# A change to a kernel

A Trainium2 kernel in raw Bass. Each change is traced through the code before it is run; then its result is given, and at the end why.

## The inputs

From the reference program:

~~~python
D_MODEL = 1024
BATCH = 1
SEQ = 256
DEPTH = 1
D_PLE = 256
HEAD_DIM = 64
ROPE_DIM = HEAD_DIM // 4
ROPE_THETA = 500000.0
N_HEADS_A = 8
N_HEADS_B = 8
WIDTH_A = N_HEADS_A * HEAD_DIM
WIDTH_B = N_HEADS_B * HEAD_DIM
N_IDX_HEADS = 8
IDX_DIM = 64
TOPK_MAX = 256
Q_BLOCK = 128
EPS = 1e-6
NEG = -1e30
SPLITS = (WIDTH_A, HEAD_DIM, HEAD_DIM, WIDTH_A,
          N_IDX_HEADS * IDX_DIM, IDX_DIM, N_IDX_HEADS,
          WIDTH_B, WIDTH_B, WIDTH_B, N_HEADS_B, WIDTH_B)
D_IN = sum(SPLITS)
DEPTH_2 = 2
N_MIXERS = 2
MEM_LEN = 256
MEM_HEADS = 4
MEM_WIDTH = MEM_HEADS * HEAD_DIM
TOK_WIDTH = D_MODEL - MEM_WIDTH
MOBA_HEADS = TOK_WIDTH // HEAD_DIM
MOBA_BLOCK = 256
MOBA_TOPK = 3
Q_CHUNK = 128
POOL_WINDOWS = (2, 4, 8, 16)
POOL_GROUPS = len(POOL_WINDOWS)
POOL_GROUP_WIDTH = TOK_WIDTH // POOL_GROUPS
D_FF = 4 * D_MODEL
ROPE_THETA_2 = 10000.0
NEG_2 = -1e30
N_POOL_LAYERS = (DEPTH_2 + 1) // 2
N_MOBA_LAYERS = DEPTH_2 // 2
_drawn_inputs = setup_inputs
def setup_inputs(seed=0):
    out = dict(first_inputs(seed))
    for name, value in second_inputs(seed + 1).items():
        if name != "x":
            out[name + "_2"] = value
    return out
def setup_inputs(seed=0):
    import zlib
    import numpy as np
    out = dict(_drawn_inputs(seed))
    spreads = {}
    factors = {'g_post': 4.299,
     'g_ple': 4.56,
     'g_mem_2': 8.0,
     'moba_q_gain_2': 8.0,
     'moba_k_gain_2': 8.0,
     'mem_q_gain_2': 8.0,
     'mem_k_gain_2': 8.0}
    for name, (base, spread) in spreads.items():
        noise = np.random.default_rng([zlib.crc32(name.encode()), seed]).standard_normal(out[name].shape)
        drawn = base * np.exp(spread * noise) if base else spread * noise
        out[name] = __import__('jax').numpy.asarray(drawn.astype(out[name].dtype))
    for name, factor in factors.items():
        out[name] = (out[name] * factor).astype(out[name].dtype)
    return out
~~~

## The kernel

This version passes the check below. Parts that the changes do not touch are left out, as marked.

~~~python
from contextlib import ExitStack
import numpy as np
import concourse.bass as bass
from concourse import mybir
ALU = mybir.AluOpType
ACT = mybir.ActivationFunctionType
AX = mybir.AxisListType
F32 = mybir.dt.float32
F32R = mybir.dt.float32r
BF16 = mybir.dt.bfloat16
P = 128
S = 256
NT = S // P
D = 1024
KT = D // P
HD = 64
# ... lines 17 to 27 left out
SCALE = HD ** -0.5
# ... lines 29 to 60 left out
N_PAIRS = len(HEADS) // 2
N_IDX = 4
N_GATES = 8
RUN1, RUN2, RUN3 = range(0, 12), range(12, 14), range(14, 22)
def kind_of(n):
    return "idx" if n < N_IDX else HEADS[2 * (n - N_IDX)][0]
def width0(n):
    return S if kind_of(n).startswith("mem") else P
def own_k(n):
    return n in (0, 8) or kind_of(n) in ("fox", "mem0", "mem1", "moba")
# ... lines 71 to 76 left out
READERS = {"in": "av", "merge": "a", "kv": "av", "brb": "v", "bra": "v", "wo": "v", "ple": "a", "gate": "a",
           "pool": "av", "out": "", "moba": "av"}
# ... lines 79 to 89 left out
def fill_of(n):
    def unit_of(first, block, i, ks=range(4)):
        return (first + i, block + i // 2, i % 2, ks)
# ... lines 93 to 128 left out
def build(nc, a, out):
    with ExitStack() as ctx:
        def sb(name, shape, dt=F32):
            return ctx.enter_context(nc.sbuf_tensor(name, shape, dt))
        def sem(name):
            return ctx.enter_context(nc.semaphore(name))
# ... lines 135 to 137 left out
        x = sb("x", [P, NT, D])
        tok = sb("tok", [P, NT, D])
        a_hi = sb("a_hi", [P, KT, S], F32R)
        a_lo = sb("a_lo", [P, KT, S], F32R)
        b_hi = sb("b_hi", [P, KT, S], F32R)
# ... lines 143 to 151 stand in the diff
        mask = sb("mask", [P, P])
        mask_b = sb("mask_b", [P, P], BF16)
        tri = sb("tri", [P, S])
        rope_a = sb("rope_a", [P, 2, NT, 8])
        rope_m = sb("rope_m", [P, 2, NT, 32])
        gain_cols = sb("gain_cols", [P, 60])
        gain_bc = sb("gain_bc", [P, D])
        head_gain = sb("head_gain", [P, 2, HD])
# ... lines 160 to 162 left out
        c_b = sb("c_b", [P, S], BF16)
        pick_b = sb("pick_b", [P, 8], BF16)
        top8 = sb("top8", [P, NT, 8])
        sel_b = sb("sel_b", [P, P + S], BF16)
        wis = sb("wis", [P, NT, 8])
        fgt = sb("fgt", [P, 6, NT, 8])
        mx = sb("mx", [P, N_PAIRS, NT, 2])
        nmx = sb("nmx", [P, N_PAIRS, NT, 2])
        psums = sb("psums", [P, N_PAIRS, NT, 2])
        prec = sb("prec", [P, N_PAIRS, NT, 2])
# ... lines 173 to 180 stand in the diff
        def group_bank(g):
            if g - G_MLP0 in (2, 3) or g - G_MLP1 in (2, 3):
                return bank[g % 2]
            if G_TOK0 <= g < G_MLP0:
                return bank[5 + (g - G_TOK0) % 2]
            return bank[4 + g] if g < 4 else b_tr[g % 2]
        pj = proj[:].rearrange("p (t n) -> p t n", t=NT)
        xf = x[:].rearrange("p t n -> p (t n)")
        score, gate_s, gated, gate_t = xf[:, 0:P + S], xf[:, 384:640], xf[:, 640:896], xf[:, 896:1152]
# ... lines 190 to 219 left out
        consts_made, gains_tr, gains_made = sem("consts_made"), sem("gains_tr"), sem("gains_made")
        sq_done, rstd_done = sem("sq_done"), sem("rstd_done")
        qk_tr, qk_cp, gate_tr, gate_th, gate_cp = (sem(n) for n in ("qk_tr", "qk_cp", "gate_tr", "gate_th", "gate_cp"))
        idx_acc, sel_made, zeros_made, v_made = sem("idx_acc"), sem("sel_made"), sem("zeros_made"), sem("v_made")
        rope_idx, rope_dsa = sem("rope_idx"), sem("rope_dsa")
        f_abs, f_ln, f_log, c_ready, c_made = sem("f_abs"), sem("f_ln"), sem("f_log"), sem("c_ready"), sem("c_made")
        s_ready, max_done, exp_done, p_ready, pt_ready, pt_cp_a, pt_cp_v, pv_done = (sem(n) for n in (
            "s_ready", "max_done", "exp_done", "p_ready", "pt_ready", "pt_cp_a", "pt_cp_v", "pv_done"))
        pair_tmp, pair_hi, pair_lo = sem("pair_tmp"), sem("pair_hi"), sem("pair_lo")
# ... lines 229 to 238 left out
        head_sum, ident_made, head_sq = sem("head_sum"), sem("ident_made"), sem("head_sq")
        act_chain, vec_chain, pool_chain = sem("act_chain"), sem("vec_chain"), sem("pool_chain")
        class Linker:
            def __init__(self, eng, chain):
                self.eng, self.chain, self.n = eng, chain, 0
            def step(self):
                self.n += 1
                return self.chain, 1
            def wait(self):
                self.eng.wait_ge(self.chain, self.n)
            def __call__(self, ins):
                ins.then_inc(*self.step())
                self.wait()
        def pair_cols(pr):
# ... lines 253 to 256 left out
            if kind == "fox":
                return dict(q=h0[:, :, QB + c:QB + c + P], k=h0[:, :, KB + c:KB + c + P],
                            gate=h0[:, :, GB + c:GB + c + P], v=h0[:, :, VB + c:VB + c + P])
            if kind == "dsa":
                return dict(q=h0[:, :, QA + c:QA + c + P], gate=h0[:, :, GA + c:GA + c + P],
                            k=k_twice.rearrange("p t q d -> p t (q d)"), v=v_twice.rearrange("p t q d -> p t (q d)"))
            if kind == "moba":
# ... lines 264 to 270 left out
        def qk_cols(n):
            if kind_of(n) == "idx":
                return dict(q=pj[:, :, QI + P * n:QI + P * n + P], k=k_twice.rearrange("p t q d -> p t (q d)"))
            return pair_cols(n - N_IDX)
        def pair_ktile(pr):
# ... lines 276 to 294 stand in the diff
            if u < U_MERGE:
                c, n = IN_BLOCKS[u // 2]
                return a["w_in"][0].rearrange("(k p) n -> p k n", p=P)[:, 4 * (u % 2):4 * (u % 2) + 4, c:c + n]
            if U_MERGE <= u < U_BR:
                return cut(a["w_merge"][0], u % 2, (u - U_MERGE) // 2)
# ... lines 300 to 320 left out
            if U_OUT1 <= u < U_FF1:
                kts, c = OUT1_KTILES[(u - U_OUT1) // 2], (u - U_OUT1) % 2
                w = a["w_out_2"][1].rearrange("(k p) n -> p k n", p=P)
                return [w[:, kt:kt + 2, c * CB:c * CB + CB] for kt in kts[::2]]
# ... lines 325 to 337 left out
        def gain_of_rows(u):
            for first, lay in ((U_KV0, 0), (U_KV1, 1)):
                if first <= u < first + 2:
                    return GAIN_MEM + 8 * lay + 4 * (u - first)
# ... lines 342 to 344 left out
        def normed_heads(what):
            if what.startswith("memk"):
                v = memkv[:, int(what[4]), :, 0:S]
            elif what.startswith("memq"):
# ... lines 349 to 352 left out
            return v.rearrange("p t (n d) -> p t n d", d=HD)
        block = ctx.enter_context(nc.Block())
# ... lines 355 to 408 left out
        def _(gp):
# ... lines 410 to 437 left out
            def rotate(c0, done):
                v = pj[:, :, c0:c0 + 9 * HD].rearrange("p t (n d) -> p t n d", d=HD)
                x1, x2 = v[:, :, :, 0:8], v[:, :, :, 8:16]
                for t in range(NT):
                    cs, sn = (rope_a[:, q, t, :].unsqueeze(1).to_broadcast([P, 9, 8]) for q in range(2))
                    for q, (src, f) in enumerate(((x1, cs), (x2, sn), (x2, cs), (x1, sn))):
                        gp.tensor_tensor(rope_t[:, q, t], src[:, t], f, ALU.mult).then_inc(*link.step())
                link.wait()
                gp.tensor_tensor(x1, rope_t[:, 0], rope_t[:, 1], ALU.subtract).then_inc(*link.step())
                gp.tensor_tensor(x2, rope_t[:, 2], rope_t[:, 3], ALU.add).then_inc(*link.step())
# ... lines 448 to 450 left out
                for q in range(2):
                    gp.tensor_copy(k_twice[:, :, q, :], pj[:, :, c0 + 8 * HD:c0 + 9 * HD]).then_inc(*link.step())
# ... lines 453 to 459 left out
            for q in range(2):
                gp.tensor_copy(v_twice[:, :, q, :], pj[:, :, VA:VA + HD]).then_inc(v_made, 1)
            gp.wait_ge(pt_ready, 8)
            gp.dma_start(p_tok, a["p"][0, 0].rearrange("(t p) n -> p t n", p=P)).then_inc(p_landed, 16)
            gp.wait_ge(pair_lo, 8)
# ... lines 465 to 490 left out
            def norm_and_rotate(what):
# ... lines 492 to 495 left out
                if w:
                    link(gp.tensor_tensor(scaled, v, head_factor(what), ALU.mult))
                    gp.tensor_tensor(v, scaled, cos, ALU.mult).then_inc(*link.step())
# ... lines 499 to 504 left out
                gp.tensor_tensor(v[:, :, :, 0:h], v[:, :, :, 0:h], by_sin[:, :, :, h:HD], ALU.subtract)\
                  .then_inc(*link.step())
                gp.tensor_tensor(v[:, :, :, h:HD], v[:, :, :, h:HD], by_sin[:, :, :, 0:h], ALU.add)\
                  .then_inc(*link.step())
# ... lines 509 to 532 left out
            for w in range(2):
                for t in range(NT):
                    for c in range(2):
                        for h in (0, HD // 2):
                            gp.tensor_tensor(rot_tab[:, w, t, c, h:h + HD // 2], rope_m[:, c, t, :],
                                             head_gain[:, w, h:h + HD // 2], ALU.mult).then_inc(*link.step())
# ... lines 539 to 549 left out
        def _(act):
            def split(u, slot, land, n):
# ... lines 552 to 555 left out
                if g is None:
                    act.activation(w_hi[:, slot, 0:n], landing[land][:, 0:n], ACT.Copy).then_inc(hi_ready, 1)
# ... lines 558 to 566 left out
            def group(g, dst, k, gain=None):
# ... lines 568 to 572 left out
                else:
                    act.activation(dst[:, k, :], ps[:, 0:S], ACT.Copy, scale=gain_cols[:, gain + k:gain + k + 1])
                    act.activation(dst[:, k + 1, :], ps[:, S:2 * S], ACT.Copy,
                                   scale=gain_cols[:, gain + k + 1:gain + k + 2]).then_inc(tr_hi, 1)
# ... lines 577 to 594 left out
            def scaled(dst, k, r, n=CB):
                act.wait_ge(rstd_done, r + 1)
                act.activation(dst, bank[pair_bank(k)][:, 0:n], ACT.Copy, scale=stat[:, 2, r, 0:1]).then_inc(free_a, 1)
            def evac(k):
# ... lines 599 to 602 left out
                if kind == "merge":
                    c = (k - B_MERGE) * CB
                    for t in range(NT):
                        ins = act.activation(m_sig[:, t, c:c + CB], bank[pair_bank(k) + t][:, :], ACT.Tanh,
                                             scale=stat[:, 3, 0, t:t + 1])
# ... lines 608 to 613 left out
                if kind == "moba":
# ... lines 615 to 634 left out
            def head_squares(what, k):
# ... lines 636 to 639 left out
                act.activation(sq.rearrange("p (t n d) -> p t n d", t=NT, d=HD), normed_heads(what), ACT.Square)\
                   .then_inc(head_sq, 1)
            def last_step(n):
                if n + 1 in RUN3:
                    copy_qk(n + 1)
                exps(n, (0,))
                if n - 2 in RUN3:
                    out_hi(n - 2)
                exps(n, (1,))
# ... lines 649 to 656 left out
                for u, k, half_, ks in fill_of(n):
                    if 3 in ks and u < U_MOBA + 7:
                        unit(u)
                late_unit(n)
            def copy_qk(n):
# ... lines 662 to 692 stand in the diff
                pr = n - N_IDX
                if pr < N_GATES:
                    act.wait_ge(pair_tmp, pr + 1)
# ... lines 696 to 702 stand in the diff
                    act.wait_ge(gate_cp, g)
                act.activation(gate_t[:], b_t[:, 0:S], ACT.Tanh, scale=0.5).then_inc(gate_th, 1)
            def copy_pt(n):
                act.wait_ge(pt_ready, n - N_IDX + 1)
                act.activation(probT[:, 0:2 * S], b_t[:, :], ACT.Copy).then_inc(pt_cp_a, 1)
            def step(run, n):
                if n > run[-1]:
                    for u, k, half_, ks in fill_of(n):
                        if len(ks) == 4:
                            unit(u)
                if n + 1 in run:
                    copy_qk(n + 1)
                if n in run:
                    relus(n) if n < N_IDX else exps(n)
                if gate_at(n) is not None:
                    gate_tanh(gate_at(n))
                if n - 2 in run and n - 2 >= N_IDX:
                    out_hi(n - 2)
                if n <= run[-1]:
                    fill(n)
                if n == 0:
                    act.wait_ge(f_abs, 1)
                    act.activation(fgt[:, 2], fgt[:, 1], ACT.Exp).then_inc(act_chain, 1)
                    act.wait_ge(act_chain, 1)
                    act.activation(fgt[:, 3], fgt[:, 2], ACT.Ln, bias=1.0).then_inc(f_ln, 1)
                if n == 2:
                    act.activation(nmx[:, 0, 0, :], fgt[:, 1, 0, 0:2], ACT.Exp)
                if n - 1 in run and n - 1 >= N_IDX:
                    copy_pt(n - 1)
                late_unit(n)
# ... lines 733 to 735 left out
            act.activation(ident_b[:], ident[:], ACT.Copy).then_inc(ident_made, 1)
            act.wait_ge(gains_made, 1)
            act.wait_ge(half_landed, 16)
            act.activation(w_hi[:, 0, 0:2 * CIN], landing[0][:, 0:2 * CIN], ACT.Copy).then_inc(half_ready, 1)
# ... lines 740 to 742 left out
            act.activation(w_hi[:, 0, 2 * CIN:4 * CIN], landing[0][:, 2 * CIN:4 * CIN], ACT.Copy).then_inc(hi_ready, 1)
# ... lines 744 to 748 left out
            with act.Fori(0, NBLK_LOOP // 2) as i:
                for j in range(4):
# ... lines 751 to 753 left out
                    act.activation(w_hi[:, c % RING, 0:4 * CIN], landing[c % RAW_IN][:, 0:4 * CIN], ACT.Copy)\
                       .then_inc(hi_ready, 1)
                    if j % 2:
                        act.wait_ge(unit_used, i * 4 + (j + 2))
                        act.activation(proj[:, bass.ds((i * 2 + j // 2) * CIN + IN_BLOCKS[0][0], CIN)],
                                       bank[2 * (j // 2)][:, 0:CIN], ACT.Copy, scale=stat[:, 2, 0, 0:1]).then_inc(free_a, 1)
            dense(2 * NBLK_LOOP, NBLK_LOOP, RUN1[0])
            act.wait_ge(half_rstd, 1)
            for n in steps_of(RUN1):
                step(RUN1, n)
# ... lines 764 to 791 left out
            def gate_half(c):
                for t in range(NT):
                    ins = act.activation(m_hi[:, t, c * CB:c * CB + CB], bank[pair_bank(B_GATE + c) + t][:, :], ACT.Tanh,
                                         scale=0.5)
# ... lines 796 to 815 left out
            def mlp(base, lay, r, gx, gain):
                def hidden_relu(used, ups, free):
                    if free is not None:
                        act.wait_ge(ff_lo, free)
                    for f in range(4):
# ... lines 821 to 824 left out
                        act.activation(hidden[:, f, :], b_hid[f][:, 0:S], ACT.Relu).then_inc(ff_relu, 1)
                def hidden_hi(n, used, k=0):
                    act.wait_ge(ff_sq, n)
                    act.wait_ge(unit_used, used)
                    act.activation(b_hi[:, k:k + 4, :], hidden, ACT.Copy).then_inc(ff_hi, 1)
# ... lines 830 to 864 left out
            first, second = RUN2
# ... lines 866 to 914 left out
        def _(dve):
# ... lines 916 to 920 left out
            def split(v):
# ... lines 922 to 932 left out
                dve.tensor_tensor(w_lo[:, v % RING, 0:n], landing[land_slot(v)][:, 0:n],
                                  w_hi[:, v % RING, 0:n].bitcast(F32), ALU.subtract).then_inc(lo_ready, 1)
            def group(g, hi, lo, k, gain=None):
                dve.wait_ge(tr_hi, g + 1)
                ps = group_bank(g)
                if gain is None:
                    dve.tensor_tensor(lo[:, k:k + 2, :], ps[:, :].rearrange("p (k n) -> p k n", k=2),
                                      hi[:, k:k + 2, :].bitcast(F32), ALU.subtract).then_inc(tr_lo, 1)
# ... lines 941 to 975 left out
            def head_squares(what, k):
# ... lines 977 to 988 left out
                dve.tensor_reduce(hstat[:, NORMED.index(what), 0, :], sq.rearrange("p (n d) -> p n d", d=HD),
                                  AX.X, ALU.add).then_inc(head_sum, 1)
# ... lines 991 to 995 left out
            def fill(n):
                for i, (u, k, half_, ks) in enumerate(fill_of(n)):
# ... lines 998 to 1004 left out
                    if i and n - 1 >= N_IDX:
# ... lines 1006 to 1008 left out
                    if i == 0 and n in RUN1 and kind_of(n) == "fox":
                        select_round(2 * (n - N_IDX) + 1)
# ... lines 1011 to 1015 left out
            def add_half(c, b, r=None):
                for t in range(NT):
                    xs = x[:, t, c * CB:c * CB + CB]
                    if r is None:
                        ins = dve.tensor_tensor(xs, xs, bank[b + t][:, :], ALU.add)
                    else:
                        ins = dve.scalar_tensor_tensor(xs, bank[b + t][:, :], stat[:, 3, r, t:t + 1], xs, ALU.mult, ALU.add)
                ins.then_inc(x_half, 1)
            def select_round(n):
# ... lines 1025 to 1034 left out
                if n == TOPK // 8 - 1:
                    link(dve.tensor_scalar(sel_b[:], score[:], TAKEN / 2, NEG, ALU.is_ge, ALU.mult))
                    for c in (0, P + P):
                        ins = dve.tensor_tensor(sel_b[:, c:c + P], sel_b[:, c:c + P], mask_b[:], ALU.min)
                    ins.then_inc(sel_made, 1)
            def add_scores(n):
                for t in range(NT):
                    dve.wait_ge(exp_done, 2 * n + t + 1)
                for h in range(2):
                    for t, c, w in ((0, 0, P), (1, P, S)):
                        src, w_ = prob_of(n, t)[:, h, :], wis[:, t, 2 * n + h:2 * n + h + 1]
                        if n + h == 0:
                            ins = dve.tensor_scalar(score[:, c:c + w], src, w_, None, ALU.mult)
                        else:
                            ins = dve.scalar_tensor_tensor(score[:, c:c + w], src, w_, score[:, c:c + w], ALU.mult, ALU.add)
                    if h == 0:
                        link(ins)
                ins.then_inc(idx_acc, 1)
# ... lines 1053 to 1078 stand in the diff
                dve.wait_ge(pv_done, pr + 1)
# ... lines 1080 to 1086 stand in the diff
                dve.wait_ge(pair_hi, pr + 1)
                if pr < N_GATES:
# ... lines 1089 to 1095 stand in the diff
                    dve.wait_ge(pair_tmp, g)
                dve.scalar_tensor_tensor(gate_s[:], gate_t[:], 1.0, b_t[:, 0:S], ALU.add, ALU.mult).then_inc(gate_cp, 1)
            def copy_pt(n):
                src, dst = second_keys(n)
                dve.wait_ge(pt_ready, n - N_IDX + 1)
                dve.tensor_copy(probT[:, dst], src).then_inc(pt_cp_v, 1)
            def step(run, n):
                done = n - 2 in run and n - 2 >= N_IDX
                if n > run[-1]:
                    for u, k, half_, ks in fill_of(n):
                        if len(ks) == 4:
                            unit(u)
                if n == 3:
                    forget_sums()
                if n in run:
                    add_scores(n) if n < N_IDX else maxima(n)
                if n in run and kind_of(n) == "fox":
                    select_round(2 * (n - N_IDX))
                if done and n - 2 - N_IDX < N_GATES:
                    gate_product(n - 2)
                if n in run and n >= N_IDX:
                    normalise(n)
                if done and n in run:
                    out_lo(n - 2)
                if gate_at(n) is not None:
                    gate_sum(gate_at(n))
                if done and n > run[-1]:
                    out_lo(n - 2)
                for squares_ in SQUARES_AT.get(n, ()):
                    head_squares(*squares_)
                if n == 0:
                    forget_input()
                if n == 2:
                    forget_log()
                fill(n)
                if n - 1 in run and n - 1 >= N_IDX and len(fill_of(n)) == 1:
                    copy_pt(n - 1)
                late_unit(n)
            def last_step(n):
# ... lines 1135 to 1137 left out
                normalise(n, (0,))
                if n - 2 in RUN3:
                    out_lo(n - 2)
                normalise(n, (1,))
# ... lines 1142 to 1150 left out
            def forget_input():
                dve.wait_ge(const_landed, 16 * N_SMALL)
                dve.memset(f_rep, 0.0).then_inc(*link.step())
                link(dve.tensor_tensor(fgt[:, 0], pj[:, :, FB:FB + 8], bias_f[:].unsqueeze(1).to_broadcast([P, NT, 8]),
# ... lines 1155 to 1158 left out
                link(dve.tensor_tensor(pick_b[:], ident[:, 0:8], ident[:, 32:40], ALU.add))
                link(dve.tensor_tensor(pick_b[:], pick_b[:], ident[:, 64:72], ALU.add))
                dve.tensor_copy(mask_b[:], mask[:]).then_inc(consts_made, 1)
                dve.wait_ge(consts_made, 1)
            def forget_log():
                dve.wait_ge(f_ln, 1)
                for q in range(3):
                    ins = dve.tensor_tensor(f_rep[:, :, 32 * q:32 * q + 8], fgt[:, 5], fgt[:, 3], ALU.subtract)
                ins.then_inc(f_log, 1)
            def forget_sums():
                dve.wait_ge(c_ready, 1)
                dve.tensor_copy(gain_cols[:, 8:60], b_t[:, S:S + 52]).then_inc(*link.step())
                link(dve.tensor_scalar(c_rest, b_t[:, 0:S], -1.0 / SCALE, None, ALU.mult))
                dve.tensor_tensor(gain_cols[:, GAIN_HEAD:GAIN_HEAD + 2], gain_cols[:, GAIN_HEAD:GAIN_HEAD + 2],
                                  gain_cols[:, GAIN_HEAD + 2:GAIN_HEAD + 4], ALU.mult).then_inc(*link.step())
                link(dve.tensor_copy(c_b[:], c_rest))
                link(dve.tensor_tensor(c_rest, c_rest, c_b[:], ALU.subtract))
# ... lines 1176 to 1182 stand in the diff
            dve.wait_ge(gains_tr, 1)
            dve.tensor_copy(gain_cols[:, 0:8], b_t[:, 0:8]).then_inc(gains_made, 1)
            dve.wait_ge(gains_made, 1)
            dve.wait_ge(tr_ready, G_H + 1)
            for k in range(2):
                ins = dve.tensor_scalar(a_hi[:, k, :], group_bank(G_H)[:, k * S:k * S + S],
                                        gain_cols[:, GAIN_PRE + k:GAIN_PRE + k + 1], None, ALU.mult)
# ... lines 1190 to 1197 left out
            with dve.Fori(0, NBLK_LOOP // 2) as i:
                for j in range(4):
                    c = j + LOOK
                    dve.wait_ge(hi_ready, i * 4 + (c + 1))
                    dve.tensor_tensor(w_lo[:, c % RING, 0:4 * CIN], landing[c % RAW_IN][:, 0:4 * CIN],
                                      w_hi[:, c % RING, 0:4 * CIN].bitcast(F32), ALU.subtract).then_inc(lo_ready, 1)
                    if j % 2:
                        dve.wait_ge(unit_used, i * 4 + (j + 2))
                        dve.tensor_scalar(proj[:, bass.ds((i * 2 + j // 2) * CIN + (DIN + IN_BLOCKS[0][0]), CIN)],
                                          bank[2 * (j // 2) + 1][:, 0:CIN], stat[:, 2, 0, 1:2], None, ALU.mult)\
# ... lines 1208 to 1212 left out
            for n in steps_of(RUN1):
                step(RUN1, n)
            for c in range(2):
                cols = slice(c * CB, c * CB + CB)
# ... lines 1217 to 1223 left out
                for t in range(NT):
                    ins = dve.scalar_tensor_tensor(tok[:, t, cols], m_sig[:, t, cols], 1.0,
                                                   bank[pair_bank(B_BR + 2 + c) + t][:, :], ALU.add, ALU.mult)
# ... lines 1227 to 1234 left out
            groups(G_MEM, 0, b_hi, b_lo)
            unit(U_WO + 3)
            groups(G_MEM, 2, b_hi, b_lo)
# ... lines 1238 to 1241 left out
            for c in range(2):
                cols = slice(c * CB, c * CB + CB)
                for t in range(NT):
                    ins = dve.scalar_tensor_tensor(m_hi[:, t, cols], bank[pair_bank(B_WO + c) + t][:, :],
# ... lines 1246 to 1285 left out
            def mlp(base, lay, gx, gain):
# ... lines 1287 to 1299 left out
                def chunk(i, peeled):
                    for r in range(4):
# ... lines 1302 to 1304 left out
                        else:
                            dve.wait_ge(hi_ready, i * 4 + (base + c + 1))
                            dve.tensor_tensor(w_lo[:, (base + c) % RING, :], raw[:, (base + c) % RAW, :],
                                              w_hi[:, (base + c) % RING, :].bitcast(F32), ALU.subtract).then_inc(lo_ready, 1)
# ... lines 1309 to 1347 left out
            first, second = RUN2
# ... lines 1349 to 1402 left out
        def _(pe):
            def product(u, slot, hi, lo, k0, banks, first, last, n=CB, kts=4, col=0, used=True, mid=(), ks=None):
                pe.wait_ge(lo_ready, u + 1)
                pitch = n if kts == 4 else D
                for k in ks or range(kts):
# ... lines 1408 to 1410 left out
                    kt = k0[k] if isinstance(k0, tuple) else k0 + k
# ... lines 1412 to 1487 left out
            def qk_parts(n):
                if n:
                    pe.wait_ge(qk_cp, n)
                if n - 3 >= N_IDX:
                    pe.wait_ge(pt_cp_v, n - 3 - N_IDX + 1)
                kind = kind_of(n)
                if kind == "idx":
                    pe.wait_ge(rope_idx, 1)
                if kind == "fox":
                    blocks_read(NBLK_LOOP)
                if kind == "dsa":
                    pe.wait_ge(rope_dsa, 1)
                if kind == "moba":
                    pe.wait_ge(moba_made, 2 * (HEADS[2 * (n - N_IDX)][1] // 4) + 2)
                if kind[:3] == "mem":
# ... lines 1503 to 1505 left out
                for i, what in enumerate(("q", "k") if own_k(n) else ("q",)):
                    for t in range(NT):
                        ins = pe.transpose(b_io[:, i * S + t * P:i * S + t * P + P], cols[what][:, t], ident[:])
                ins.then_inc(qk_tr, 1)
            def gate_part(g):
# ... lines 1511 to 1515 left out
                for t in range(NT):
                    ins = pe.transpose(b_t[:, t * P:t * P + P], src[:, t], ident[:])
                ins.then_inc(gate_tr, 1)
            def first_parts(n, k):
                return {2: both(lambda: blocks_read(k), lambda: qk_parts(n))}
# ... lines 1521 to 1551 stand in the diff
                pe.wait_ge(p_ready, pr + 1)
                if pr:
                    pe.wait_ge(pt_cp_a, pr)
                    pe.wait_ge(pt_cp_v, pr)
                if pr < N_GATES:
                    pe.wait_ge(gate_cp, pr + 1)
                for h in range(2):
                    for t in range(NT):
                        pe.transpose(b_t[:, h * S + t * P:h * S + t * P + P], prob_of(n, t)[:, h, 0:P], ident[:])
                second = second_keys(n)[0].rearrange("p (h n) -> p h n", h=2)
                last = next(r[-1] for r in (RUN1, RUN2, RUN3) if n in r)
                pe.wait_ge(qk_cp, min(n + 2, last) + 1)
                for h in range(2):
                    for i, t in enumerate(range(NT) if w0 == S else (1,)):
                        ins = pe.transpose(second[:, h, i * P:i * P + P], prob_of(n, t)[:, h, P:S], ident[:])
                ins.then_inc(pt_ready, 1)
            def values(n):
                kind, pr, w0 = kind_of(n), n - N_IDX, width0(n)
                if kind == "dsa":
                    pe.wait_ge(v_made, 2)
                if kind == "moba":
# ... lines 1573 to 1575 left out
                if pr:
                    pe.wait_ge(pair_lo, pr)
                v = pair_cols(pr)["v"]
                pT = [probT[:, 0:2 * S].rearrange("p (h n) -> p h n", h=2),
                      probT[:, second_keys(n)[1]].rearrange("p (h n) -> p h n", h=2)]
# ... lines 1581 to 1587 stand in the diff
                kind = BLOCKS[k]
                if half_ != 1 and 0 in ks:
                    banks_free(k)
                if kind in ("brb", "out"):
                    pe.wait_ge(pair_lo, 4 if kind == "brb" else 14)
                if k == B_BR:
                    pe.wait_ge(exp_done, 2 * RUN1[-1] + 1)
                hi, lo = (b_hi, b_lo) if kind in ("brb", "out") else (a_hi, a_lo)
                width = IN_BLOCKS[k][1] if kind == "in" else CB
                k0 = OUT1_KTILES[0] if kind == "out" else 4 if half_ == 1 or kind == "brb" else 0
                product(u, u % RING, hi, lo, k0, banks_of(k), half_ != 1, half_ != 0, width, mid=mid, ks=ks)
            def values_and_gate(n):
                if n - 2 >= N_IDX:
                    values(n - 2)
                if gate_at(n) is not None:
                    gate_part(gate_at(n))
            def step(run, n):
                if n > run[-1]:
                    (fill_,) = fill_of(n)
                    if len(fill_[3]) == 4:
                        one_fill(fill_, {2: lambda: values_and_gate(n)})
                    else:
                        one_fill(fill_)
                        values_and_gate(n)
                    if n - 1 in run:
                        transposes(n - 1)
                    return
                logits(n)
                if n + 1 in run:
                    qk_parts(n + 1)
                if n - 2 in run:
                    values_and_gate(n)
                elif gate_at(n) is not None:
                    gate_part(gate_at(n))
                for fill_ in fill_of(n):
                    one_fill(fill_)
                if n == 2:
                    pe.wait_ge(f_log, 1)
                    pe.matmul(b_t[:, 0:S], f_rep[:, 0], tri[:], start=True, stop=False)
                    pe.matmul(b_t[:, P:S], f_rep[:, 1], tri[:, 0:P], start=False, stop=True)
                    pe.transpose(b_t[:, S:S + 52], gain_rows, ident[0:52, 0:52]).then_inc(c_ready, 1)
                if n - 1 in run and n - 1 >= N_IDX:
                    transposes(n - 1)
            def last_step(n):
                logits(n)
# ... lines 1633 to 1637 left out
                if n - 2 in RUN3:
                    transposes(n - 1)
                    one_fill(fill_)
                else:
                    one_fill(fill_, {2: lambda: transposes(n - 1)} if n - 1 in RUN3 else ())
# ... lines 1643 to 1649 stand in the diff
            pe.wait_ge(x_landed, 16 * NT)
            for g in range(2):
                group(G_H + g, x, 2 * g)
            pe.wait_ge(gains_made, 1)
            def in_pair(i, by_terms):
                for r in range(2):
                    pe.wait_ge(free_a, i * 2 + (r + 1))
                    pe.wait_ge(free_v, i * 2 + (r + 1))
                    for half_ in range(2):
                        j = 2 * r + half_
                        if j < by_terms:
                            product_by_terms(j, a_hi, a_lo, 4 * half_, bank[2 * r:2 * r + 2], CIN)
                        else:
                            product(i * 4 + j, j, a_hi, a_lo, 4 * half_, bank[2 * r:2 * r + 2], half_ == 0, half_ == 1, CIN)
# ... lines 1664 to 1667 left out
            dense(2 * NBLK_LOOP, NBLK_LOOP, a_hi, a_lo, ((), first_parts(RUN1[0], NBLK_LOOP - 1)))
            for n in steps_of(RUN1):
                step(RUN1, n)
            for c in range(2):
                k, u = B_BR + 2 + c, U_BR + 2 + c
                banks_free(k)
                product(u, u % RING, b_hi, b_lo, 0, banks_of(k), True, True,
                        mid=lower(G_MERGED, tok, merged, 1) if c else {0: lambda: pe.wait_ge(pair_lo, 7),
                                                                       3: lambda: pe.wait_ge(pair_lo, 8)})
# ... lines 1677 to 1679 left out
            dense(U_KV1, B_KV1, b_hi, b_lo, ({0: split_by(G_MEM, 1), 2: groups(G_P, p_tok, 3, p_landed, 16)},
# ... lines 1681 to 1692 left out
            dense(U_KV0, B_KV0, b_hi, b_lo, ((), {1: groups(G_MIX0, x, 0, x_half, X_PLE + 1),
                                                  2: groups(G_MIX0, x, 1, x_half, X_PLE + 1)}))
            def mlp(base, lay, gx, x_before, after):
                def up(u, half_, slot, mid=(), read=None):
# ... lines 1697 to 1700 left out
                    for k, f in order:
                        if k in mid and f == 0:
                            mid[k]()
                        w = slice(k * CB + f * P, k * CB + f * P + P)
# ... lines 1705 to 1754 left out
            first, second = RUN2
# ... lines 1756 to 1775 left out
            dense(U_OUT0, B_OUT0, b_hi, b_lo,
                  ({0: split_by(G_TOK0, 0), 1: groups(G_TOK0, tok, 1, y_made, 2),
                    2: both(groups(G_TOK0, tok, 2, y_made, 2), split_by(G_TOK0, 1))},
                   {0: both(split_by(G_TOK0, 2), lambda: pe.wait_ge(pair_lo, 10))}))
# ... lines 1780 to 1790 left out
            product(u, u % RING, b_hi, b_lo, OUT1_KTILES[1], banks_of(B_OUT1), False, True,
                    mid={0: lambda: pe.wait_ge(pair_lo, 16), 2: lambda: pe.wait_ge(pair_lo, 17),
                         3: lambda: pe.wait_ge(pair_lo, 18)})
# ... lines 1794 to 1833 left out
~~~

## The check

Each version is built for the chip and then run in the instruction-level simulator with its race detector on. The run must end, and the outputs must be finite and agree with the reference within bounds. A version can fail by a data race, a semaphore race, a deadlock, NaN or inf, wrong values, a read of memory that it has not written, or a refusal by the build. The simulator fills memory that was never written with NaN and refuses most reads of bytes that still belong to an earlier tile.

## Change 1, to the kernel above

~~~diff
--- before.py
+++ after.py
@@ -143,9 +143,8 @@
         b_lo = sb("b_lo", [P, KT, S], F32R)
         proj = sb("proj", [P, NT * DIN])
         m = sb("m", [P, NT * 2 * D])
-        qT = sb("qT", [P, S])
-        k_own = sb("k_own", [P, 2, S])
-        k_shared = sb("k_shared", [P, 2, S])
+        qk = sb("qk", [P, 2, S])
+        k_shared = sb("k_shared", [P, S])
         memkv = sb("memkv", [P, 2, NT, CB])
         ident = sb("ident", [P, P])
         ident_b = sb("ident_b", [P, P], BF16)
@@ -173,8 +172,10 @@
         stat = sb("stat", [P, 4, 8, 2 * NT])
         hstat = sb("hstat", [P, N_NORMED, 2, NT * 4])
         half = sb("half", [P, NT * 4])
-        bank = [ctx.enter_context(nc.psum_tensor(f"bank{i}", [P, 512], F32)) for i in range(8)]
-        b_t, b_io, b_s0, b_s1, b_v, b_tr = bank[2], bank[3], bank[4], bank[5:7], bank[7], bank[6:8]
+        lower_banks = [ctx.enter_context(nc.psum_tensor(f"bank{i}", [P, 512], F32)) for i in range(4)]
+        upper_banks = ctx.enter_context(nc.psum_tensor("bank4", [P, 4, 512], F32))
+        bank = [b[:, :] for b in lower_banks] + [upper_banks[:, i, :] for i in range(4)]
+        b_t, b_io, b_tr = bank[2], bank[3], bank[6:8]
         b_hid = bank[4:8]
         def bank_mixed(q, t):
             return (bank[t], bank[4 + 2 * t])[q]
@@ -276,19 +277,21 @@
             kind, j = HEADS[2 * pr]
             return {"fox": 4, "dsa": 0, "mem0": 6, "moba": 0, "mem1": 6}[kind] + j // 2
         def k_of(n):
-            return k_shared if kind_of(n) in ("idx", "dsa") else k_own
+            return k_shared[:, :] if kind_of(n) in ("idx", "dsa") else qk[:, 1, :]
         def prob_of(n, t):
             w = width0(n) if t == 0 else S
             return probs[n % 2][:, 2 * S * t:2 * S * t + 2 * w].rearrange("p (h n) -> p h n", h=2)
-        def logits_of(n, t):
-            w = width0(n) if t == 0 else S
-            return (b_s0 if t == 0 else b_s1[n % 2])[:, 0:2 * w].rearrange("p (h n) -> p h n", h=2)
+        def logits_of(n):
+            first = 2 if n == RUN2[-1] else n % 2
+            return upper_banks[:, first:first + 2, :].rearrange("p h (t n) -> p h t n", t=NT)
+        def out_of(n):
+            return bank[5 if n == RUN2[0] else 7][:, 0:S]
         def second_keys(n):
             return b_io[:, 0:2 * width0(n)], slice(2 * S, 2 * S + 2 * width0(n))
-        def query_factor(n, t):
+        def query_factor(n, h):
             kind, j = HEADS[2 * (n - N_IDX)]
             i = NORMED.index(f"memq{kind[3]}" if kind[:3] == "mem" else f"q{j // 4}")
-            return hstat[:, i, 1, 4 * t + j % 4:4 * t + j % 4 + 2]
+            return hstat[:, i, 1, :].rearrange("p (t e) -> p t e", t=NT)[:, :, j % 4 + h]
         def unit_source(u):
             def cut(w, half_, c, n=CB):
                 return w.rearrange("(k p) n -> p k n", p=P)[:, 4 * half_:4 * half_ + 4, c * n:c * n + n]
@@ -662,31 +665,36 @@
                 act.wait_ge(qk_tr, n + 1)
                 if kind_of(n)[:3] == "mem":
                     g = GAIN_HEAD + int(kind_of(n)[3])
-                    ins = act.activation(qT[:], b_io[:, 0:S], ACT.Copy, scale=gain_cols[:, g:g + 1])
+                    act.activation(qk[:, 0, :], b_io[:, 0:S], ACT.Copy, scale=gain_cols[:, g:g + 1])
+                    ins = act.activation(qk[:, 1, :], b_io[:, S:2 * S], ACT.Copy)
+                elif own_k(n) and kind_of(n) in ("fox", "moba"):
+                    ins = act.activation(qk[:, :, :], b_io[:, :].rearrange("p (q n) -> p q n", q=2), ACT.Copy)
                 else:
-                    ins = act.activation(qT[:], b_io[:, 0:S], ACT.Copy)
-                if own_k(n):
-                    act.wait_ge(zeros_made, 1)
-                    act.activation(k_of(n)[0:HD, 0, :], b_io[0:HD, S:2 * S], ACT.Copy)
-                    ins = act.activation(k_of(n)[HD:P, 1, :], b_io[HD:P, S:2 * S], ACT.Copy)
+                    if n == 0:
+                        act.wait_ge(zeros_made, 1)
+                    ins = act.activation(qk[:, 0, :], b_io[:, 0:S], ACT.Copy)
+                    if own_k(n):
+                        ins = act.activation(k_of(n), b_io[:, S:2 * S], ACT.Copy)
                 ins.then_inc(qk_cp, 1)
             def relus(n):
                 if n >= 2:
                     act.wait_ge(idx_acc, n - 1)
+                act.wait_ge(s_ready, 2 * n + 2)
                 for t in range(NT):
-                    act.wait_ge(s_ready, 2 * n + t + 1)
-                    act.activation(prob_of(n, t), logits_of(n, t), ACT.Relu).then_inc(exp_done, 1)
-            def exps(n, tiles=range(NT)):
+                    act.activation(prob_of(n, t), logits_of(n)[:, :, t, 0:width0(n) if t == 0 else S], ACT.Relu)\
+                       .then_inc(exp_done, 1)
+            def exps(n, heads=range(2)):
                 pr = n - N_IDX
                 if pr >= 2:
                     act.wait_ge(pt_ready, pr - 1)
                 else:
                     act.wait_ge(idx_acc, n - 1)
-                for t in tiles:
-                    act.wait_ge(max_done, 2 * pr + t + 1)
-                    for h in range(2):
-                        factor = SCALE if pr < N_GATES else query_factor(n, t)[:, h:h + 1]
-                        ins = act.activation(prob_of(n, t)[:, h, :], logits_of(n, t)[:, h, :], ACT.Exp, scale=factor,
+                for h in heads:
+                    act.wait_ge(max_done, 2 * pr + h + 1)
+                    for t in range(NT):
+                        factor = SCALE if pr < N_GATES else query_factor(n, h)[:, t:t + 1]
+                        logits = logits_of(n)[:, h, t, 0:width0(n) if t == 0 else S]
+                        ins = act.activation(prob_of(n, t)[:, h, :], logits, ACT.Exp, scale=factor,
                                              bias=nmx[:, pr, t, h:h + 1], accum_out=psums[:, pr, t, h:h + 1])
                     ins.then_inc(exp_done, 1)
             def out_hi(n):
@@ -696,7 +704,7 @@
                     act.activation(b_hi[:, pair_ktile(pr), :], gated[:], ACT.Copy).then_inc(pair_hi, 1)
                     return
                 act.wait_ge(pv_done, pr + 1)
-                act.activation(b_hi[:, pair_ktile(pr), :], b_v[:, 0:S], ACT.Copy).then_inc(pair_hi, 1)
+                act.activation(b_hi[:, pair_ktile(pr), :], out_of(n), ACT.Copy).then_inc(pair_hi, 1)
             def gate_tanh(g):
                 act.wait_ge(gate_tr, g + 1)
                 if g:
@@ -1053,26 +1061,30 @@
                 dve.wait_ge(idx_acc, n + 1)
             def maxima(n):
                 pr = n - N_IDX
-                for t in range(NT):
-                    dve.wait_ge(s_ready, 2 * n + t + 1)
-                    link(dve.tensor_reduce(mx[:, pr, t, :], logits_of(n, t), AX.X, ALU.max))
+                for h in range(2):
+                    dve.wait_ge(s_ready, 2 * n + h + 1)
+                    if width0(n) == S:
+                        link(dve.tensor_reduce(mx[:, pr, :, h], logits_of(n)[:, h], AX.X, ALU.max))
+                    else:
+                        dve.tensor_reduce(mx[:, pr, 0:1, h], logits_of(n)[:, h, 0, 0:P], AX.X, ALU.max).then_inc(*link.step())
+                        link(dve.tensor_reduce(mx[:, pr, 1:2, h], logits_of(n)[:, h, 1, :], AX.X, ALU.max))
                     if pr < N_GATES:
-                        ins = dve.tensor_scalar(nmx[:, pr, t, :], mx[:, pr, t, :], -SCALE, None, ALU.mult)
+                        ins = dve.tensor_scalar(nmx[:, pr, :, h], mx[:, pr, :, h], -SCALE, None, ALU.mult)
                     else:
                         if kind_of(n)[:3] == "mem":
                             dve.wait_ge(memq_made, int(kind_of(n)[3]) + 1)
-                        ins = dve.scalar_tensor_tensor(nmx[:, pr, t, :], mx[:, pr, t, :], -1.0, query_factor(n, t),
+                        ins = dve.scalar_tensor_tensor(nmx[:, pr, :, h], mx[:, pr, :, h], -1.0, query_factor(n, h),
                                                        ALU.mult, ALU.mult)
                     ins.then_inc(max_done, 1)
-            def normalise(n, tiles=range(NT)):
+            def normalise(n, heads=range(2)):
                 pr = n - N_IDX
-                for t in tiles:
-                    dve.wait_ge(exp_done, 2 * n + t + 1)
-                    link(dve.reciprocal(prec[:, pr, t], psums[:, pr, t]))
-                    for h in range(2):
+                for h in heads:
+                    dve.wait_ge(exp_done, 2 * n + h + 1)
+                    link(dve.reciprocal(prec[:, pr, :, h], psums[:, pr, :, h]))
+                    for t in range(NT):
                         p_h = prob_of(n, t)[:, h, :]
                         ins = dve.tensor_scalar(p_h, p_h, prec[:, pr, t, h:h + 1], None, ALU.mult)
-                if t == NT - 1:
+                if h == 1:
                     ins.then_inc(p_ready, 1)
             def gate_product(n):
                 pr = n - N_IDX
@@ -1080,7 +1092,7 @@
                 dve.wait_ge(gate_cp, pr + 1)
                 if pr:
                     dve.wait_ge(pair_lo, pr)
-                dve.scalar_tensor_tensor(gated[:], b_v[:, 0:S], 0.5, gate_s[:], ALU.mult, ALU.mult).then_inc(pair_tmp, 1)
+                dve.scalar_tensor_tensor(gated[:], out_of(n), 0.5, gate_s[:], ALU.mult, ALU.mult).then_inc(pair_tmp, 1)
             def out_lo(n):
                 pr = n - N_IDX
                 kt = pair_ktile(pr)
@@ -1089,7 +1101,7 @@
                     dve.tensor_tensor(b_lo[:, kt, :], gated[:], b_hi[:, kt, :].bitcast(F32), ALU.subtract).then_inc(pair_lo, 1)
                     return
                 dve.wait_ge(pv_done, pr + 1)
-                dve.tensor_tensor(b_lo[:, kt, :], b_v[:, 0:S], b_hi[:, kt, :].bitcast(F32), ALU.subtract).then_inc(pair_lo, 1)
+                dve.tensor_tensor(b_lo[:, kt, :], out_of(n), b_hi[:, kt, :].bitcast(F32), ALU.subtract).then_inc(pair_lo, 1)
             def gate_sum(g):
                 dve.wait_ge(gate_th, g + 1)
                 if g:
@@ -1176,7 +1188,7 @@
                 link(dve.tensor_copy(c_next, c_rest))
                 dve.tensor_copy(c_b[32:64], c_next[32:64])
                 dve.tensor_tensor(c_b[64:P], c_rest[64:P], c_next[64:P], ALU.subtract).then_inc(c_made, 1)
-            for zero in (k_own, k_shared):
+            for zero in (qk, k_shared):
                 ins = dve.memset(zero[:], 0.0)
             ins.then_inc(zeros_made, 1)
             dve.sem_inc(free_v, 2)
@@ -1521,31 +1533,32 @@
             def logits(n):
                 kind, pr = kind_of(n), n - N_IDX
                 pe.wait_ge(qk_cp, n + 1)
-                for t in range(NT):
-                    w, out = width0(n) if t == 0 else S, logits_of(n, t)
-                    if t == 0:
-                        if n:
-                            pe.wait_ge(exp_done, 2 * (n - 1) + 1)
-                    elif n >= 2:
-                        pe.wait_ge(exp_done, 2 * (n - 2) + 2)
-                    open_ = kind[:3] in ("idx", "mem")
-                    ins = pe.matmul(out, qT[:, t * P:t * P + P], k_of(n)[:, :, 0:w], start=True, stop=open_)
-                    if kind == "fox":
-                        pe.wait_ge(c_made, 1)
-                        for h in range(2):
-                            pe.matmul(out[:, h, :], pick_b[:, 2 * pr + h:2 * pr + h + 1].to_broadcast([P, P]), c_b[:, 0:w],
+                if n and n != RUN2[-1]:
+                    pe.wait_ge(exp_done, 2 * (n - 1) + (1 if n % 2 == 0 and n > N_IDX else 2))
+                alone = kind[:3] in ("idx", "mem")
+                keys = [(t, width0(n) if t == 0 else S) for t in range(NT)]
+                for t, w in keys:
+                    for h in range(2):
+                        rows = slice(HD * h, HD * h + HD)
+                        ins = pe.matmul(logits_of(n)[:, h, t, 0:w], qk[rows, 0, t * P:t * P + P], k_of(n)[rows, 0:w],
+                                        start=alone or t == 0, stop=alone)
+                        if alone and t == 1:
+                            ins.then_inc(s_ready, 1)
+                if alone:
+                    return
+                pe.wait_ge(ident_made, 1)
+                pe.wait_ge(consts_made, 1)
+                pe.wait_ge(c_made if kind == "fox" else sel_made, 1)
+                for h in range(2):
+                    for t, w in keys:
+                        out = logits_of(n)[:, h, t, 0:w]
+                        if kind == "fox":
+                            pe.matmul(out, pick_b[:, 2 * pr + h:2 * pr + h + 1].to_broadcast([P, P]), c_b[:, 0:w],
                                       start=False, stop=False)
-                    if kind == "dsa":
-                        pe.wait_ge(ident_made, 1)
-                        pe.wait_ge(sel_made, 1)
-                        c = 0 if t == 0 else P
-                        ins = pe.matmul(out, ident_b[:], sel_b[:, c:c + w].unsqueeze(1).to_broadcast([P, 2, w]),
-                                        start=False, stop=True)
-                    elif not open_:
-                        pe.wait_ge(ident_made, 1)
-                        pe.wait_ge(consts_made, 1)
-                        ins = pe.matmul(out[:, :, w - P:w], ident_b[:], mask_b[:].unsqueeze(1).to_broadcast([P, 2, P]),
-                                        start=False, stop=True)
+                        if kind == "dsa":
+                            ins = pe.matmul(out, ident_b[:], sel_b[:, t * P:t * P + w], start=False, stop=t == 1)
+                        else:
+                            ins = pe.matmul(out[:, w - P:w], ident_b[:], mask_b[:], start=False, stop=t == 1)
                     ins.then_inc(s_ready, 1)
             def transposes(n):
                 pr, w0 = n - N_IDX, width0(n)
@@ -1581,7 +1594,7 @@
                 for t, c in ((0, 0), (1, S - w0)):
                     for h in range(2):
                         rows = slice(HD * h, HD * h + HD)
-                        ins = pe.matmul(b_v[rows, c:S], v[:, t, rows], pT[t][:, h], start=t == 0, stop=t == 1)
+                        ins = pe.matmul(out_of(n)[rows, c:S], v[:, t, rows], pT[t][:, h], start=t == 0, stop=t == 1)
                 ins.then_inc(pv_done, 1)
             def one_fill(fill_, mid=()):
                 u, k, half_, ks = fill_
@@ -1643,7 +1656,7 @@
             pe.sem_inc(unit_used, 1)
             pe.wait_ge(zeros_made, 1)
             for _ in range(4):
-                pe.matmul(bank[7][:, 0:S], k_own[:, 0, 0:P], k_shared[:, 0, :], start=True, stop=True)
+                pe.matmul(bank[7][:, 0:S], qk[:, 0, 0:P], k_shared[:, :], start=True, stop=True)
             pe.wait_ge(early_landed, 16)
             pe.wait_ge(pre_landed, 16)
             pe.transpose(b_t[:, 0:8], pre_rows, ident[0:8, 0:8]).then_inc(gains_tr, 1)
~~~

### Trace

1. Diff, in order.
   - `qT`, `k_own` and the two-plane `k_shared` become `qk` [P,2,S] and `k_shared` [P,S], so SBUF shrinks.
   - Banks 4..7 become one tensor `upper_banks` [P,4,512]. `b_s0`, `b_s1`, `b_v` go.
   - `logits_of(n)` spans two banks, one per head, with both t inside. `out_of(n)` is bank 5 for n=12, else bank 7. `query_factor` goes by head.
   - `copy_qk`, `relus` and `exps` (per head) change; `out_hi` uses `out_of`.
   - `maxima` and `normalise` go per head; `gate_product`, `out_lo` and the zero memsets are renamed.
   - PE `logits` uses 64-row operands and new waits and start flags. `values` and the warm-up matmuls follow.

2. Bank map. n even gives 4,5; n odd gives 5,6; n=13 gives 6,7. Each head holds 2*256 fp32 = 2 KiB, exactly one bank. Output goes to 7, or 5 for n=12. Each matmul output `[:, h, t, 0:w]` stays in one bank, since t=1 is columns 256..511.

3. Does the block-diagonal removal keep the values? Before, k had zeros in the opposite half and K=128. Now `qk[rows, 0, ...]` and `k_of(n)[rows, 0:w]` contract rows 0..63 for h=0 and 64..127 for h=1. The k of idx and dsa comes from `k_twice`, which holds k in both halves, so one full copy of `b_io[:, S:2 * S]` serves both heads. The products are the same, with no stale half.

4. Row tiles 0 and 64 may run concurrently, and the Trainium skill's PSUM page says two row tiles must not write one bank at once. Issue order is (t0,h0), (t0,h1), (t1,h0), (t1,h1); h=0 always writes bank `first`, h=1 always `first+1`. Within a step the tiles never meet in a bank. The K=128 bias matmul on head 0 follows a row-64 matmul that targets the other bank. Start partitions 0 and 64 are legal for both operands.

5. Written bits. For fox, head 0: t=0 with start clears the bank's bits and writes columns 0..127. t=1 with `start=False` finds columns 256..511 clear and overwrites. Bias and mask with start=False then add. For idx/mem each matmul has start=True; the second clears bits, not the t=0 data, and nothing accumulates later. For the other kinds the t=0 region gets no stop of its own, but stop has no effect on the data. Values stand.

6. Bias terms. `sel_b[:, t * P:t * P + w]` gives 0..127 and 128..383, the old `c` values. The mask lands on `w - P:w` of each t. The fox term uses `c_b[:, 0:w]` per head as before.

7. Reuse waits, trips by hand.
   - n=1 (5,6) waits exp_done 2, both relus of n=0.
   - n=4 (4,5) follows an idx step with t-wise increments: `n > N_IDX` is false, so 2*3+2 = 8. Right.
   - n=6 waits 2*5+1 = 11: head 0 of n=5 (bank 5) is read, head 1 sits in bank 6, untouched.
   - n=7 waits 2*6+2 = 14, covering head 1 of n=6 in bank 5.
   - n=12 waits 23, head 0 of n=11 in bank 5.
   - n=14 waits 27, while 4,5 belonged to n=12. n=21 waits 42.
   DVE's maximum reads precede each exp through `max_done`, so they are covered.

8. n=13 has no wait. Bank 6 last held head 1 of n=11; `transposes(11)` waited on p_ready 8, which needs exp_done 24. Bank 7 last held the output of n=11, and the branch product waits `pair_lo` 8. Transpose groups also use banks 6,7 between the runs. The old code reached bank 7 only at `values(12)`, so the new write is earlier than before; whether DVE's `tr_lo` reads are waited for first lies in left-out lines. This stays a risk, not a finding.

9. Bank 5 for `out_of(12)`: its logits were read before p_ready for n=12. `values(13)` waits `pair_lo` 9, so later PE work is ordered behind the readers. Group G_TOK0 also uses bank 5; its group 0 is issued in left-out lines, while groups 1 and 2 lie in the later dense call. Nothing printed shows a conflict.

10. `if k == B_BR: pe.wait_ge(exp_done, 2 * RUN1[-1] + 1)` is unchanged. Value 23 formerly freed banks 4 and 5 (old n=11 t=0, n=10 t=1). Now it means head 0 of n=11, bank 5, with bank 4 already free. The same pair is free; `pair_bank` itself is left out.

11. Readers meeting writers in a bank: for idx/mem, `s_ready` rises at (t1,h0) while PE writes only bank first+1. For the others, head 0's increment follows its mask matmul, and PE then touches only head 1. ACT's exp of h=0 and DVE's maximum of h=1 use different banks. `relus` waits 2n+2 before a read that spans both.

12. `copy_qk` hazards. ACT overwrites `qk` for n+1 after qk_tr n+2, an increment on transposes issued behind `logits(n)`. The skill's TensorE page has matmuls completing in program order, so the reads are over. The DVE memset of `qk` is ordered by `zeros_made` at n=0, and later steps follow on ACT. The warm-up matmuls read zeroed `qk` after `zeros_made`. In the mem branch the increment is on the second ACT copy; the queue is FIFO as before.

13. Softmax. `mx[:, pr, :, h]` is [P,2], matching the reduced [P,2,256]. The P-wide case writes 0:1 and 1:2 and links both. `query_factor(n, h)[:, t:t+1]` indexes 4t + j%4 + h, the old element. `exps` increments after t=1 of each head; `normalise` waits 2n+h+1 and then reads `psums[:, pr, :, h]`. `last_step` passes (0,) and (1,), now heads, and p_ready comes at h=1 only. The ACT dummy write to `nmx[:, 0, 0, :]` at n=2 precedes exp_done 8, which orders `maxima(4)`.

14. New waits and deadlock. `consts_made` comes from step 0 on DVE; `sel_made` for moba is already set by n=11; `c_made` now stands after the raw products but needs only n=2 work on PE. No cycle. `bank` entries are now APs; the uses printed slice them, which is allowed.

15. Weighing. No printed line yields a fault. The riskiest access is the unwaited write of logits(13) into banks 6 and 7. p_ready 8 closes bank 6 against the attention readers and `pair_lo` 8 closes bank 7 against n=11's output, with the group evacuations unseen. Second is the bank 5 output of n=12, guarded by `pair_lo` 9. The forecast is a pass; a data race there is the likeliest alternative.

Verdict before the run: it passes the check (chance of passing: 75 in 100).

### Result

The version passed the check.

## Why change 1 passed

A near version failed with a data race:

~~~text
PsumBankConflict: PSUM bank conflict (core 0): Activation READ(bank4) and the earlier DVE READ(bank4) both use PSUM bank 4, partitions 0-31, and nothing orders them: the earlier instruction is DVE instruction #76 and engine Activation is only synchronized with DVE instructions through #75.
Prior Instruction I-1689 : DVE TensorReduce out=[dt.float32@mx_set+2:[[72, 128], [1, 2]]] in=[dt.float32@bank4_set+256:[[2048, 128], [512, 2], [1, 256]]] op=AluOpType.max axis=AxisListType.X  update:S[vec_chain]++1
[cut]
~~~

From that version to this one (the hunks that bear on the fault; 2 others are left out):

~~~diff
--- before.py
+++ after.py
@@ -282,15 +282,15 @@
             w = width0(n) if t == 0 else S
             return probs[n % 2][:, 2 * S * t:2 * S * t + 2 * w].rearrange("p (h n) -> p h n", h=2)
-        def logits_of(n, t):
+        def logits_of(n):
             first = 2 if n == RUN2[-1] else n % 2
-            return upper_banks[:, first:first + 2, t * S:t * S + (width0(n) if t == 0 else S)]
+            return upper_banks[:, first:first + 2, :].rearrange("p h (t n) -> p h t n", t=NT)
         def out_of(n):
             return bank[5 if n == RUN2[0] else 7][:, 0:S]
         def second_keys(n):
             return b_io[:, 0:2 * width0(n)], slice(2 * S, 2 * S + 2 * width0(n))
-        def query_factor(n, t):
+        def query_factor(n, h):
             kind, j = HEADS[2 * (n - N_IDX)]
             i = NORMED.index(f"memq{kind[3]}" if kind[:3] == "mem" else f"q{j // 4}")
-            return hstat[:, i, 1, 4 * t + j % 4:4 * t + j % 4 + 2]
+            return hstat[:, i, 1, :].rearrange("p (t e) -> p t e", t=NT)[:, :, j % 4 + h]
         def unit_source(u):
             def cut(w, half_, c, n=CB):
@@ -689,9 +690,10 @@
                 else:
                     act.wait_ge(idx_acc, n - 1)
-                for t in tiles:
-                    act.wait_ge(max_done, 2 * pr + t + 1)
-                    for h in range(2):
-                        factor = SCALE if pr < N_GATES else query_factor(n, t)[:, h:h + 1]
-                        ins = act.activation(prob_of(n, t)[:, h, :], logits_of(n, t)[:, h, :], ACT.Exp, scale=factor,
+                for h in heads:
+                    act.wait_ge(max_done, 2 * pr + h + 1)
+                    for t in range(NT):
+                        factor = SCALE if pr < N_GATES else query_factor(n, h)[:, t:t + 1]
+                        logits = logits_of(n)[:, h, t, 0:width0(n) if t == 0 else S]
+                        ins = act.activation(prob_of(n, t)[:, h, :], logits, ACT.Exp, scale=factor,
                                              bias=nmx[:, pr, t, h:h + 1], accum_out=psums[:, pr, t, h:h + 1])
                     ins.then_inc(exp_done, 1)
@@ -1060,24 +1062,28 @@
             def maxima(n):
                 pr = n - N_IDX
-                dve.wait_ge(s_ready, n + 1)
-                for t in range(NT):
-                    link(dve.tensor_reduce(mx[:, pr, t, :], logits_of(n, t), AX.X, ALU.max))
+                for h in range(2):
+                    dve.wait_ge(s_ready, 2 * n + h + 1)
+                    if width0(n) == S:
+                        link(dve.tensor_reduce(mx[:, pr, :, h], logits_of(n)[:, h], AX.X, ALU.max))
+                    else:
+                        dve.tensor_reduce(mx[:, pr, 0:1, h], logits_of(n)[:, h, 0, 0:P], AX.X, ALU.max).then_inc(*link.step())
+                        link(dve.tensor_reduce(mx[:, pr, 1:2, h], logits_of(n)[:, h, 1, :], AX.X, ALU.max))
                     if pr < N_GATES:
-                        ins = dve.tensor_scalar(nmx[:, pr, t, :], mx[:, pr, t, :], -SCALE, None, ALU.mult)
+                        ins = dve.tensor_scalar(nmx[:, pr, :, h], mx[:, pr, :, h], -SCALE, None, ALU.mult)
                     else:
                         if kind_of(n)[:3] == "mem":
                             dve.wait_ge(memq_made, int(kind_of(n)[3]) + 1)
-                        ins = dve.scalar_tensor_tensor(nmx[:, pr, t, :], mx[:, pr, t, :], -1.0, query_factor(n, t),
+                        ins = dve.scalar_tensor_tensor(nmx[:, pr, :, h], mx[:, pr, :, h], -1.0, query_factor(n, h),
                                                        ALU.mult, ALU.mult)
                     ins.then_inc(max_done, 1)
-            def normalise(n, tiles=range(NT)):
+            def normalise(n, heads=range(2)):
                 pr = n - N_IDX
-                for t in tiles:
-                    dve.wait_ge(exp_done, 2 * n + t + 1)
-                    link(dve.reciprocal(prec[:, pr, t], psums[:, pr, t]))
-                    for h in range(2):
+                for h in heads:
+                    dve.wait_ge(exp_done, 2 * n + h + 1)
+                    link(dve.reciprocal(prec[:, pr, :, h], psums[:, pr, :, h]))
+                    for t in range(NT):
                         p_h = prob_of(n, t)[:, h, :]
                         ins = dve.tensor_scalar(p_h, p_h, prec[:, pr, t, h:h + 1], None, ALU.mult)
-                if t == NT - 1:
+                if h == 1:
                     ins.then_inc(p_ready, 1)
             def gate_product(n):
@@ -1529,30 +1535,30 @@
                 pe.wait_ge(qk_cp, n + 1)
                 if n and n != RUN2[-1]:
-                    pe.wait_ge(exp_done, 2 * (n - 1) + 2)
-                open_ = kind[:3] in ("idx", "mem")
-                for t in range(NT):
-                    out = logits_of(n, t)
+                    pe.wait_ge(exp_done, 2 * (n - 1) + (1 if n % 2 == 0 and n > N_IDX else 2))
+                alone = kind[:3] in ("idx", "mem")
+                keys = [(t, width0(n) if t == 0 else S) for t in range(NT)]
+                for t, w in keys:
                     for h in range(2):
                         rows = slice(HD * h, HD * h + HD)
-                        ins = pe.matmul(out[:, h, :], qk[rows, 0, t * P:t * P + P], k_of(n)[rows, 0:out.shape[2]],
-                                        start=open_ or t == 0, stop=open_)
-                for t in range(NT if not open_ else 0):
-                    out = logits_of(n, t)
-                    w = out.shape[2]
-                    if kind == "fox":
-                        pe.wait_ge(c_made, 1)
-                        for h in range(2):
-                            pe.matmul(out[:, h, :], pick_b[:, 2 * pr + h:2 * pr + h + 1].to_broadcast([P, P]), c_b[:, 0:w],
+                        ins = pe.matmul(logits_of(n)[:, h, t, 0:w], qk[rows, 0, t * P:t * P + P], k_of(n)[rows, 0:w],
+                                        start=alone or t == 0, stop=alone)
+                        if alone and t == 1:
+                            ins.then_inc(s_ready, 1)
+                if alone:
+                    return
+                pe.wait_ge(ident_made, 1)
+                pe.wait_ge(consts_made, 1)
+                pe.wait_ge(c_made if kind == "fox" else sel_made, 1)
+                for h in range(2):
+                    for t, w in keys:
+                        out = logits_of(n)[:, h, t, 0:w]
+                        if kind == "fox":
+                            pe.matmul(out, pick_b[:, 2 * pr + h:2 * pr + h + 1].to_broadcast([P, P]), c_b[:, 0:w],
                                       start=False, stop=False)
-                    pe.wait_ge(ident_made, 1)
-                    pe.wait_ge(consts_made, 1)
-                    if kind == "dsa":
-                        pe.wait_ge(sel_made, 1)
-                    for h in range(2):
                         if kind == "dsa":
-                            ins = pe.matmul(out[:, h, :], ident_b[:], sel_b[:, t * P:t * P + w], start=False, stop=t == 1)
+                            ins = pe.matmul(out, ident_b[:], sel_b[:, t * P:t * P + w], start=False, stop=t == 1)
                         else:
-                            ins = pe.matmul(out[:, h, w - P:w], ident_b[:], mask_b[:], start=False, stop=t == 1)
-                ins.then_inc(s_ready, 1)
+                            ins = pe.matmul(out[:, w - P:w], ident_b[:], mask_b[:], start=False, stop=t == 1)
+                    ins.then_inc(s_ready, 1)
             def transposes(n):
                 pr, w0 = n - N_IDX, width0(n)
~~~

The easiest place to break was the overlap of DVE's maximum with ScalarE's exponentials. Each step's logits now fill two banks, one per head, with both t in each bank.

In the near version `maxima` went by t. Its reduce for t=1, printed as `bank4_set+256:[[2048, 128], [512, 2], [1, 256]]` with output `mx_set+2`, is pair 0 (n=4) and reads columns 256..511 of banks 4 and 5. The `max_done` increment for t=0 had already released the t=0 exponentials. The Activation read of bank 4 is likely the head 0 one: it is synchronized only through DVE #75, while the reduce is #76. The columns are disjoint, but the bank and quadrant are the same.

The rule comes from the message, and the PSUM page agrees: two engines may not access one bank and quadrant together, reads against reads included.

Here `for h in range(2):` in `maxima`, with `logits_of(n)[:, h]`, keeps each reduce in one bank. `act.wait_ge(max_done, 2 * pr + h + 1)` then admits ScalarE to head h only after that head's reads. At n=4 ScalarE reads bank 4 while DVE reads bank 5.

PE follows the same split. Head 0's `s_ready` comes after its last write to bank `first`, and the remaining matmuls write `first+1`. For n=6, `exp_done` 11 covers the bank 5 reads of n=5, and bank 6 is not written.

The trace in hindsight. The forecast was right. Step 11 decided it, with the line that exp of h=0 and maximum of h=1 use different banks; step 7 adds the reuse counts. Recounted, they hold: 2, 8, 11, 14, 23, 27 and 42.

Step 15 ranked the write of `logits(13)` into banks 6 and 7 as the riskiest access, whereas the near run broke on the DVE and ScalarE reads that step 11 closed in one sentence.

Steps 8 and 9 rested partly on left-out group evacuations. The pass settles in the simulator that nothing unordered touches banks 6 and 7 at n=13, or bank 5 for the output of n=12. Step 10 leaves `pair_bank` unseen. Chip behaviour was not run.

To carry over. When a PSUM layout moves several heads or tiles into one bank, check that the loop which hands work from one reading engine to the next runs in units of whole banks, since two reads of disjoint columns in one bank and quadrant still conflict.
